# A change to a kernel

A Trainium2 kernel in raw Bass. Each change is traced through the code before it is run; then its result is given, and at the end why.

## The inputs

From the reference program:

~~~python
D_MODEL = 2048
BATCH = 1
SEQ = 256
DEPTH = 1
RET_HEADS = 4
RET_QK_DIM = 64
RET_V_DIM = 128
RET_WIDTH = RET_HEADS * RET_V_DIM
RET_CHUNK = 128
RET_COLS = 2 * RET_HEADS * RET_QK_DIM + 2 * RET_WIDTH
RWKV_HEADS = 8
RWKV_HEAD_DIM = 64
RWKV_WIDTH = RWKV_HEADS * RWKV_HEAD_DIM
RWKV_DECAY_RANK = 96
RWKV_A_RANK = 96
RWKV_GATE_RANK = 256
RWKV_GN_EPS = 64e-5
RWKV_COLS = 3 * RWKV_WIDTH + RWKV_DECAY_RANK + RWKV_A_RANK + RWKV_GATE_RANK
MOBA_HEADS = 8
MOBA_HEAD_DIM = 128
MOBA_WIDTH = MOBA_HEADS * MOBA_HEAD_DIM
MOBA_BLOCK = 256
MOBA_TOPK = 3
MOBA_Q_CHUNK = 32
MOBA_COLS = 3 * MOBA_WIDTH
NEG_INF = -1e30
MIX_WIDTH = RET_WIDTH + RWKV_WIDTH + MOBA_WIDTH
IN_COLS = RET_COLS + RWKV_COLS + MOBA_COLS
D_FF = 5632
CONV_WIDTH = 3
NORM_EPS = 1e-6
D_MIX = D_MODEL
D_FOURIER = D_MIX // 2
N_FOURIER_GROUPS = 4
FOURIER_GROUP = D_FOURIER // N_FOURIER_GROUPS
D_MLSTM = D_MIX - D_FOURIER
N_MLSTM_HEADS = 4
HEAD_V = D_MLSTM // N_MLSTM_HEADS
HEAD_QK = HEAD_V // 2
def setup_inputs(seed=0):
    out = dict(first_inputs(seed))
    for name, value in second_inputs(seed + 1).items():
        if name != "x":
            out[name + "_2"] = value
    return out
def setup_inputs(seed=0):
    import zlib
    import numpy as np
    out = dict(_drawn_inputs(seed))
    spreads = {}
    factors = {'rwkv_w_up': 8.0,
     'rwkv_a0': 8.0,
     'rwkv_k_k': 8.0,
     'rwkv_k_a': 8.0,
     'rwkv_ln_w': 8.0,
     'rwkv_ln_b': 8.0,
     'ffn_conv_b': 8.0,
     'norm_mix': 3.687,
     'norm_ffn': 3.528,
     'norm1_w_2': 8.0,
     'mlstm_norm_w_2': 28.191,
     'norm2_w_2': 8.0,
     'b_conv_2': 8.0,
     'norm_f_w_2': 7.708}
    for name, (base, spread) in spreads.items():
        noise = np.random.default_rng([zlib.crc32(name.encode()), seed]).standard_normal(out[name].shape)
        drawn = base * np.exp(spread * noise) if base else spread * noise
        out[name] = __import__('jax').numpy.asarray(drawn.astype(out[name].dtype))
    for name, factor in factors.items():
        out[name] = (out[name] * factor).astype(out[name].dtype)
    return out
~~~

## The kernel

This version passes the check below. Parts that the changes do not touch are left out, as marked.

~~~python
from contextlib import ExitStack, contextmanager
import numpy as np
import concourse.bass as bass
from concourse import mybir
F32 = mybir.dt.float32
F32R = mybir.dt.float32r
ALU = mybir.AluOpType
ACT = mybir.ActivationFunctionType
AX_X = mybir.AxisListType.X
P = 128
S = 256
D = 2048
KT = D // P
DFF = 5632
NFF = DFF // 512
SLAB = 1024
RING = 4
GS = KT // 2
# ... lines 19 to 21 left out
MIX1 = 13
MIX2 = 8
B1_OUT = MIX1 * GS
B1_UP = B1_OUT + 4 * GS
B1_DOWN = B1_UP + 2 * NFF * GS
DOWN_HALF = NFF * 4
B2 = B1_DOWN + 2 * DOWN_HALF
B2_OUT = B2 + MIX2 * GS
B2_UP = B2_OUT + 4 * GS
B2_DOWN = B2_UP + 2 * NFF * GS
# ... lines 32 to 41 left out
TABS = {}
_at = 0
for _name, _n in [("ident", 128), ("ones", 128), ("blk64", 128), ("strict", 128), ("incl", 128),
                  ("levels", 6 * 128), ("sel", 4), ("id64", 64), ("alibi", 256), ("retdecay", 4 * 256),
                  ("mfwd", 256), ("mbwd", 256), ("tri", 128), ("dft", 1024)]:
    TABS[_name] = (_at, _n)
    _at += _n
NTABS = _at
# ... lines 50 to 57 stand in the diff
LEAVING = (1, 0, 2, 3)
# ... lines 59 to 64 stand in the diff
    assert u < MIX_UNITS1[1] or MIX_UNITS2[0] <= u < MIX_UNITS2[1], u
    return u + 1 if u < MIX_UNITS1[1] else MIX_UNITS1[1] + u + 1 - MIX_UNITS2[0]
def by_pe(u):
    return u < MIX_UNITS1[1] or MIX_UNITS2[0] <= u < MIX_UNITS2[1]
def ada_places(n0, units, spots):
    at = {}
    for u, spot in zip(range(*units), spots):
        first = spots[u - units[0] - 1] + 4 if u > units[0] else spot - 6
        for s in range(2):
            at.setdefault(n0 + first + s, []).append((u, s))
    return at
def lo_signal(n):
    dve = sum((min(n + 1, n1) - n0) // 2 for n0, n1 in ((B1_UP, B2), (B2_UP, N_SLABS)) if n >= n0)
    if n % 2 and (B1_UP <= n < B2 or n >= B2_UP):
        return True, dve
    return False, n + 1 - dve
def lo_per(n, per):
    return per if n < B1_UP or B2 <= n < B2_UP else per // 2
# ... lines 83 to 85 left out
        at, n = TABS[name]
# ... lines 87 to 114 left out
class Count:
    def __init__(self):
        self.n, self.i, self.per, self.last = {}, None, {}, None
# ... lines 118 to 120 left out
        self.last = (sem, v if self.i is None else v + self.per.get(sem, 0) * self.i)
        return sem, 1
    @contextmanager
    def loop(self, eng, count, per):
        before = dict(self.n)
# ... lines 126 to 128 left out
        for sem in set(self.n) | set(per):
            a, b = before.get(sem, 0), self.n.get(sem, 0)
            assert b - a == per.get(sem, 0), (sem, b - a, per.get(sem, 0))
            self.n[sem] = a + (b - a) * count
        self.i, self.per, self.last = None, {}, None
class Semaphores:
    def __init__(self, nc, ctx):
        def new(name):
            return ctx.enter_context(nc.semaphore(name))
        self.w_landed = [new(f"w_landed{q}") for q in range(RING)]
# ... lines 139 to 144 left out
        self.ada_sum = new("ada_sum")
# ... lines 146 to 148 left out
        self.ada_used = new("ada_used")
# ... lines 150 to 214 left out
        self.mix_split = new("mix_split")
# ... lines 216 to 270 left out
        self.x_landed = new("x_landed")
# ... lines 272 to 281 left out
def build(nc, wstream, adastream, x_in, cols_in, conv_in, tabs_in, rw_in, wg_in, out):
    ctx = ExitStack()
    with ctx:
        sem = Semaphores(nc, ctx)
# ... lines 286 to 289 left out
        def sb(name, shape, dt=F32, offset=None):
            size = (int(np.prod(shape[1:])) * 4 + 31) // 32 * 32
            if offset is None:
                offset = base + used[0]
                used[0] += size
                assert used[0] <= total - 64, (name, used[0], total)
            t = nc.alloc_sbuf_tensor_at(name, shape, dt, offset=offset)
            return t, offset
        raw, _ = sb("raw", [P, RING, SLAB])
        whi, _ = sb("whi", [P, RING, SLAB], F32R)
        wlo, _ = sb("wlo", [P, RING, SLAB], F32R)
# ... lines 301 to 372 left out
        def pe_mix1(pe, st, mm, part, spot):
            def group(g, k0=0, k1=GS, kks=(0, 1)):
                assert st["slabs"] == g * GS + k0, (st["slabs"], g, k0)
                st["slabs"] = g * GS + k1 if kks[-1] == 1 else g * GS + k0
# ... lines 377 to 389 left out
            spot()
# ... lines 391 to 399 left out
            spot()
# ... lines 401 to 429 left out
            spot()
# ... lines 431 to 444 left out
            for t in range(4):
# ... lines 446 to 477 left out
                for l in range(1, 6):
# ... lines 479 to 494 left out
                    if l == 2:
                        spot()
# ... lines 497 to 527 left out
                spot()
            for c in range(1, 4):
# ... lines 530 to 534 left out
                for h in range(2):
                    for t in range(4):
                        m = mstate[rows(h), (c - 1) % 2, t, :]
                        ins = mm(bank[4 + h][rows(h), t * 64:t * 64 + 64], m,
                           tiles(0)[rows(h), t, c * 64:c * 64 + 64], True, True)
                        if c == 3 and h and t == 3:
                            ins.then_inc(sem.chain, 1)
                        if c < 3:
# ... lines 543 to 549 stand in the diff
            for b in range(2):
                ins = mm(bank[4 + b], blk64, halves(15)[:, b, :], True, True)
                if b:
                    ins.then_inc(sem.gn_mean, 1)
            spot()
            fill(6)
            pe.wait_ge(sem.yc_sq, 1)
            for b in range(2):
# ... lines 558 to 564 stand in the diff
                o, r, tq = bank[(6, 4, 5, 6)[h]], rows(h % 2), h // 2
                if h == 1:
                    pe.wait_ge(sem.gn_ms, 1)
                if h == 3:
                    spot()
                    fill(6)
                    pe.wait_ge(sem.ret_masked, 1)
                mm(o[:, 0:S], tiles(18)[r, 2 + tq, 0:P], tiles(18)[r, tq, :], True)
# ... lines 573 to 582 left out
            spot()
# ... lines 584 to 621 left out
            fill(8)
            moba_turn(0)
            fill(2)
            spot()
            moba_values(0)
            fill(4)
            moba_scores(1)
            spot()
# ... lines 630 to 635 stand in the diff
                act.wait_ge(sem.slab_used, (g + 1) * GS)
                nc.scalar.activation(page(dst), flat(g % 2), f, scale=scale).then_inc(sem.kept, 1)
            act.wait_ge(sem.mu1_ready, 1)
            for e, g in enumerate(LEAVING):
                his(0, LEFT_AT[e] + 3)
                act.wait_ge(sem.slab_used, LEFT_AT[e])
                for j in range(4):
                    c = 4 * g + j
# ... lines 644 to 760 left out
        def dve_mix1(dve, at, st, tt, ts, stt, unit_rows):
# ... lines 762 to 764 left out
            for e, g in enumerate(LEAVING):
                if e == 3:
                    unit_rows()
# ... lines 768 to 772 left out
            unit_rows()
# ... lines 774 to 785 left out
            unit_rows()
# ... lines 787 to 822 left out
            for t in range(4):
                unit_rows()
# ... lines 825 to 843 left out
                for l in range(1, 6):
# ... lines 845 to 847 left out
                    if l == 3:
                        unit_rows()
# ... lines 850 to 864 left out
            for c in range(1, 4):
                dve.wait_ge(sem.chain, c)
                for h in range(2):
                    r, ps = rows(h), bank[4 + h][rows(h), :].rearrange("p (k t v) -> p k t v", k=2, v=64)
                    y = tiles(15)[r, :, c * 64:c * 64 + 64]
                    if c == 1 and h == 0:
                        dve.wait_ge(sem.y_out, 4)
                    if c < 3:
                        tt(mstate[r, c % 2, :, :], ps[:, 1, :, :], HM[r, :, c, :], ALU.add).then_inc(*at.up(sem.step))
                    tt(y, ps[:, 0, :, :], y, ALU.add).then_inc(*at.up(sem.y_full if c == 3 and h else sem.step))
# ... lines 875 to 884 stand in the diff
            dve.wait_ge(sem.gn_sd, 1)
            V.reciprocal(page(4), page(4)).then_inc(*at.up(sem.step))
            dve.wait_ge(*at.last)
            tt(page(15), page(15), page(4), ALU.mult).then_inc(*at.up(sem.step))
            dve.wait_ge(*at.last)
            for j in range(4):
                y = tiles(15)[:, j, :]
# ... lines 892 to 901 left out
            unit_rows()
# ... lines 903 to 929 left out
            tt(page(13), page(13), page(14), ALU.mult).then_inc(*at.up(sem.step))
            dve.wait_ge(*at.last)
            dve.wait_ge(sem.kept, 3)
            tt(page(13), page(13), page(22), ALU.mult).then_inc(*at.up(sem.ret_out))
            moba_norm(0)
            unit_rows()
            unit_rows()
# ... lines 937 to 942 stand in the diff
                   ALU.subtract).then_inc(*at.up(sem.mix_split))
        MQ, MK, MV, MU, MG, MY, MF = 0, 1, (2, 3), (4, 5), (6, 7), (8, 9), (10, 11)
        ORDER2 = ("q", "k", "v0", "u0", "v1", "u1", "g0", "g1")
        KEPT2 = {"q": MQ, "k": MK, "v0": MV[0], "v1": MV[1], "u0": MU[0], "u1": MU[1], "g0": MG[0], "g1": MG[1]}
        MIXED2 = (MF[0], MF[1], MY[0], MY[1])
        def kept2(name):
            return 9 + ORDER2.index(name) + 1
# ... lines 950 to 962 left out
        floor_ = page(22)[:, 512:1024]
        hsq, hrms = page(13)[:, 0:512], page(13)[:, 512:768]
        mask_f, mask_b = page(20)[:, S:2 * S], page(20)[:, 0:S]
        def pe_mix2(pe, st, mm, part, spot):
            def slot(g, s):
                part(B2 + g * GS, g % 2, 2 * s, 2 * s + 2, "tok" if ORDER2[g][0] in "vu" else None,
                     (sem.h_ready, 12) if g == 0 else None)
# ... lines 970 to 976 stand in the diff
                    pe.wait_ge(sem.kept, kept2("k"))
                    pe.wait_ge(sem.rows_out, 3)
                else:
                    pe.wait_ge(sem.m_out, h)
                for jb in range(2):
                    mm(bank[4][:, jb * S:(jb + 1) * S], tiles(MK)[:, h, jb * P:(jb + 1) * P], tiles(MQ)[:, h, :],
                       jb == 0)
# ... lines 984 to 1080 left out
            head_values(3)
            slot(7, 0)
            head_rms(3)
            slot(7, 1)
            pe.wait_ge(sem.m_out, 4)
            fourier_tokens(1)
            slot(7, 2)
            fourier_channels(1)
# ... lines 1089 to 1094 stand in the diff
            def kept(name):
                g = ORDER2.index(name)
                act.wait_ge(sem.slab_used, B2 + (g + 1) * GS)
                f, scale = (ACT.Sigmoid, 1.0) if name[0] == "g" else (ACT.Copy, P ** -0.5 if name == "q" else 1.0)
                nc.scalar.activation(page(KEPT2[name]), flat(g % 2), f, scale=scale).then_inc(sem.kept, 1)
            def ahead(g, s, n=2):
                n0 = B2 + g * GS + 2 * s + 3
                his(n0, n0 + n)
# ... lines 1103 to 1155 left out
            kept("g0")
# ... lines 1157 to 1171 left out
        def dve_mix2(dve, at, st, tt, ts, stt, unit_rows):
# ... lines 1173 to 1178 left out
            unit_rows()
# ... lines 1180 to 1193 left out
            unit_rows()
# ... lines 1195 to 1217 left out
            unit_rows()
            unit_rows()
            def head(h, s):
# ... lines 1221 to 1244 left out
                    tt(pb1[:, P:S], pb1[:, P:S], pf1, ALU.add).then_inc(*at.up(sem.c_made))
                if s == 3:
                    dve.wait_ge(sem.hsum, h + 1)
                    ts(hrms, bank[5][:, 0:S], 1.0 / S, EPS, ALU.mult, ALU.add).then_inc(*at.up(sem.hms))
                    dve.wait_ge(sem.hsd, h + 1)
                    V.reciprocal(hrms, hrms).then_inc(*at.up(sem.step))
                    dve.wait_ge(*at.last)
                    for t in range(2):
# ... lines 1253 to 1264 stand in the diff
            head(3, 3)
            unit_rows()
            for n in range(2):
                dve.wait_ge(sem.kept, kept2(("g0", "g1")[n]))
                if n == 0:
                    dve.wait_ge(*at.last)
                tt(page(MY[n]), page(MY[n]), page(MG[n]), ALU.mult).then_inc(*at.up(sem.y_gated))
            for k, pg in enumerate(MIXED2):
                dve.wait_ge(sem.mix_hi, 4 + k + 1)
                tt(hlo[:, 4 * k:4 * k + 4, :], tiles(pg), hhi[:, 4 * k:4 * k + 4, :].bitcast(F32),
                   ALU.subtract).then_inc(*at.up(sem.mix_split))
        @block.sync
        def _(sp):
            st = {"unit": 0}
            def slab(n, per=0, i=0):
                if n >= RING:
                    by_dve, v = lo_signal(n - RING)
                    sp.wait_ge(sem.lo2_ready if by_dve else sem.lo_ready, v + lo_per(n - RING, per) * i)
                place = n
                if n < len(TOGETHER):
                    g, k = TOGETHER[n]
                    place = GS * g + k
                sp.dma_start(raw[:, n % RING, :],
                             wstream[bass.ds(place + per * i, 1), :, :].rearrange("a p n -> (a p) n")
                             ).then_inc(sem.w_landed[n % RING], 16)
            def ada(s, per=0, i=0):
                u = st["unit"]
                m = 2 * u + s + 2 * per * i
                if s and by_pe(u - 1):
                    sp.wait_ge(sem.ada_rows, rows_made(u - 1))
                else:
                    sp.wait_ge((sem.ada_used, sem.acc_ready)[s], u + per * i)
                sp.dma_start(ada_raw[:, s, :], adastream[bass.ds(m, 1), :, :].rearrange("a p n -> (a p) n")
                             ).then_inc(sem.ada_landed[s], 16)
                st["unit"] += s
            def mixer(n0, n1, first, units, spots):
                at = ada_places(first, units, spots)
                for n in range(n0, n1):
# ... lines 1303 to 1308 stand in the diff
                def body(n, i=0, per=0):
                    for k in range(size):
                        if k in units:
                            ada(units[k], per_turn if per else 0, i)
                        slab(n + k, per, i)
                body(n0)
                if count > 1:
                    u0 = st["unit"]
                    with sp.Fori(0, count - 1) as i:
                        body(n0 + size, i, size)
                    st["unit"] = u0 + per_turn * (count - 1)
            def down(n0, units):
                for half in range(2):
                    n = n0 + half * DOWN_HALF
                    for k in range(4):
                        slab(n + k)
                    groups(n + 4, 5, {1: 0, 4: 1} if units else {})
            def start_units(u0, u1):
                for u in range(u0, min(u1, START_UNITS)):
                    k = u % START_PAIRS
                    for s in range(2):
                        m = 2 * start_unit_id(u) + s
                        if u >= START_PAIRS:
                            sp.wait_ge((sem.ada_used, sem.ada_rows)[s], u - START_PAIRS + 1)
# ... lines 1333 to 1335 left out
            for k in range(4):
                sp.dma_start(xT[:, 4 * k:4 * k + 4, :], x_in[:, 4 * k:4 * k + 4, :]).then_inc(sem.x_landed, 16)
            sp.dma_start(tabs[:], tabs_in[:, 0:N_KEPT]).then_inc(sem.tabs_landed, 16)
            start_units(0, 2)
            for n in range(RING):
                slab(n)
            start_units(2, 6)
            for i in range(GS):
                for n in range(3 * i + 4, min(3 * i + 7, 3 * GS)):
                    slab(n)
                start_units(2 * i + 6, 2 * i + 8)
            st["unit"] = START_UNITS
            sp.dma_start(conv[:], conv_in).then_inc(sem.conv_landed, 16)
            for dst, name in ((page(19), "retdecay"), (page(20)[:, 0:S], "alibi")):
                a, n = TABS[name]
# ... lines 1351 to 1362 stand in the diff
                slab(B2 + n)
            sp.wait_ge(sem.slab_used, B2)
            a, n = TABS["dft"]
            sp.dma_start(page(19), tabs_in[:, a:a + n]).then_inc(sem.tables2_landed, 16)
# ... lines 1367 to 1373 stand in the diff
            for k in range(4):
                sp.wait_ge(sem.y_ready, k + 1)
                sp.dma_start(out[:, 4 * k:4 * k + 4, :], xT[:, 4 * k:4 * k + 4, :]
                             ).then_inc(sem.out_landed, 16)
            sp.wait_ge(sem.out_landed, 64)
        @block.gpsimd
        def _(pool):
            def stretch(n0, n1, step):
                with pool.Fori(0, (n1 - n0) // RING) as i:
                    for q in range(0, RING, step):
                        pool.wait_ge(sem.hi_ready, n0 + q + 1 + RING * i)
                        nc.gpsimd.tensor_tensor(wlo[:, q, :], raw[:, q, :], whi[:, q, :].bitcast(F32),
                                                     ALU.subtract).then_inc(sem.lo_ready, 1)
            for n0, n1, step in ((0, B1_UP, 1), (B1_UP, B2, 2), (B2, B2_UP, 1), (B2_UP, N_SLABS, 2)):
                stretch(n0, n1, step)
        @block.scalar
        def _(act):
# ... lines 1391 to 1394 left out
            def hi(n, per=0, i=0):
                if n >= N_SLABS:
                    return
                q = n % RING
                act.wait_ge(sem.w_landed[q], 16 * (n // RING + 1) + 16 * (per // RING) * i)
                if n >= RING:
                    act.wait_ge(sem.slab_used, n - RING + 1 + per * i)
                copy(whi[:, q, :], raw[:, q, :]).then_inc(sem.hi_ready, 1)
            next_hi = [0]
            def his(n0, n1):
                for n in range(max(n0, next_hi[0]), n1):
                    hi(n)
                next_hi[0] = max(n1, next_hi[0])
            def square(N, k):
                if N == 0:
                    act.wait_ge(sem.x_landed, 64)
                else:
                    act.wait_ge(sem.x_ready, 4 * (N - 1) + k + 1)
                if k >= 2:
                    act.wait_ge(sem.sq_used, 4 * N + k - 1)
# ... lines 1415 to 1425 left out
            def root(N, squared=0):
                for k in range(squared, 4):
                    square(N, k)
                act.wait_ge(sem.ms_ready, N + 1)
                fn(rstd[:], rstd[:], ACT.Sqrt).then_inc(sem.sd_ready, 1)
                if N == 2:
                    act.wait_ge(sem.ms_ready, 4)
                    fn(rstd2, rstd2, ACT.Sqrt).then_inc(sem.sd_ready, 1)
            def norm(N, hN=None, squared=0, n0=0):
                if N:
                    root(N, squared)
# ... lines 1437 to 1442 left out
            def output(n0, N, hN):
                for g in range(4):
                    his(n0 + g * GS + 3, n0 + (g + 1) * GS + 3)
                    if g > 0:
                        square(N, g - 1)
                norm(N, hN, 3, n0 + 4 * GS)
# ... lines 1449 to 1454 left out
            def ffn(n0, b):
                gb = NFF * b
                more = 2 * GS
                def turn(t, i=None):
                    n1 = n0 + more * t
                    step = 0 if i is None else i
                    for half in range(2):
                        a, z = n1 + half * GS + 3 + (half == 0), n1 + half * GS + 3 + GS
# ... lines 1463 to 1470 left out
                        act.wait_ge(sem.slab_used, n1 + (half + 1) * GS + more * step)
# ... lines 1472 to 1480 left out
                    if i is None:
                        his(n1 + more + 3, n1 + more + 4)
                    else:
                        hi(n1 + more + 3, more, i)
# ... lines 1485 to 1527 left out
            output(B1_OUT, 1, 2)
            ffn(B1_UP, 0)
# ... lines 1530 to 1532 left out
            norm(2, 3, 4, B2)
            act_mix2(act, copy, fn, his)
            output(B2_OUT, 4, 4)
            ffn(B2_UP, 1)
# ... lines 1537 to 1539 left out
        def _(pe):
# ... lines 1541 to 1550 left out
            def slab(n, p, rh, rl, first, last, per=0, i=0, kks=(0, 1)):
                ready(n, per, i)
                q = n % RING
                for kk in kks:
                    for j in range(4):
                        w = slice(kk * 512 + j * P, kk * 512 + (j + 1) * P)
                        ins = product(pair(p)[:, j, :], whi[:, q, w], wlo[:, q, w], rh[:, kk, :], rl[:, kk, :],
                                      first and kk == 0 and j % 2 == 0, last and kk == 1)
                        if kk == 1 and j == 3:
                            ins.then_inc(sem.slab_used, 1)
            def slab_tok(n, p, k, first, last, kks=(0, 1)):
                ready(n)
                q = n % RING
                for kk in kks:
                    w = slice(kk * 512, (kk + 1) * 512)
                    for tb in range(2):
                        t = slice(tb * P, (tb + 1) * P)
                        o = bank[2 * p + tb]
                        mm(o, hhi[:, 2 * k + kk, t], whi[:, q, w], first and kk == 0, False)
# ... lines 1570 to 1573 left out
            def finish(b=0, per=0, i=0):
                pe.wait_ge(sem.acc_ready, st["finished"] + 1 + per * i)
                st["finished"] += 1
                for j in range(2):
                    ins = mm(ffn_sums[:, j:j + 1], acc[:, b, 0, j * P:(j + 1) * P], ones[:, 0:1], j == 0)
                    if j:
                        ins.then_inc(sem.ada_sum, 1)
            def finish_rows(u, b=0):
                pe.wait_ge(sem.acc_ready, u + 1)
                st["finished"] = u + 1
                for j in range(2):
                    c = sums_at + 2 * (start_unit_id(u) if u < START_UNITS else u) + j
                    ins = mm(bank[7][:, c:c + 1], acc[:, b, 0, j * P:(j + 1) * P], tab("sel")[:, 0:1], j == 0)
                    if j:
                        ins.then_inc(sem.ada_sum, 1)
            def ada_half(u, s, place, rows):
                for k in range(8):
# ... lines 1591 to 1594 left out
                    if k == 7:
                        ins.then_inc((sem.ada_used, sem.ada_rows)[s], 1)
            def spot():
                u, (u0, u1), spots = st["unit"], st["units"], st["spots"]
                assert u == u1 or st["slabs"] == spots[u - u0], (u, st["slabs"])
                if u in st["after_taken"]:
                    pe.wait_ge(sem.sums_taken, st["after_taken"][u])
                if u > u0:
                    finish_rows(u - 1)
                if u == u1:
                    return
                for s in range(2):
                    pe.wait_ge(sem.ada_landed[s], 16 * (u - START_UNITS + 1))
                    ada_half(u, s, ada_raw[:, s, :], bank[7])
                st["unit"] += 1
            def part(n0, p, k0, k1, form=None, h_at=None, kks=(0, 1)):
                if k0 == 0 and kks[0] == 0 and st["free"][p]:
                    pe.wait_ge(*st["free"][p])
                for k in range(k0, k1):
                    if h_at and k % 2 == 0:
                        pe.wait_ge(h_at[0], h_at[1] + k // 2 + 1)
                    if form == "tok":
                        slab_tok(n0 + k, p, k, k == 0, k == GS - 1, kks)
                    else:
                        slab(n0 + k, p, hhi[:, 2 * k:2 * k + 2, :], hlo[:, 2 * k:2 * k + 2, :],
                             k == 0, k == GS - 1, kks=kks)
            def sums(N, k):
                pe.wait_ge(sem.sq_ready, 4 * N + k + 1)
                for j in range(4):
                    ins = mm(bank[6 if N else 0][:, 0:S], ones, tiles(13 + k % 2)[:, j, :], k == 0 and j == 0,
                       k == 3 and j == 3)
                    if j == 3:
                        ins.then_inc(sem.sq_used, 1)
            def sums2(k):
                for n in range(2):
                    pe.wait_ge(sem.sq_ready, 8 + 2 * k + n + 1)
                    for j in range(4):
                        ins = mm(bank[6][:, n * S:(n + 1) * S], ones, tiles((13, 11)[n] + k % 2)[:, j, :],
# ... lines 1633 to 1651 stand in the diff
                done = 0
                gb = NFF * b
                def body(t, i, per, units):
                    for half in range(2):
                        p = 1 - half
                        free = (sem.free_val, sem.free_gate)[half]
                        if i is None and t == 0:
                            pe.wait_ge(*st["free"][p])
                        else:
                            pe.wait_ge(free, gb + t + (0 if i is None else i))
                        for k in range(GS):
                            if i is None and t == 0 and half == 0 and k % 2 == 0:
                                pe.wait_ge(sem.h_ready, h0 + k // 2 + 1)
                            slab(n0 + 2 * GS * t + half * GS + k, p, hhi[:, 2 * k:2 * k + 2, :],
                                 hlo[:, 2 * k:2 * k + 2, :], k == 0, k == GS - 1, 2 * GS * per, 0 if i is None else i)
                        if half < units:
                            finish(0, units * per, 0 if i is None else i)
                for turns, units in segments:
                    if done == 0:
                        body(0, None, 0, units)
                        done, turns = 1, turns - 1
                    before = st["finished"]
                    with pe.Fori(0, turns) as i:
                        body(done, i, 1, units)
                    st["finished"] = before + units * turns
                    done += turns
            def down(n0, b, N, x0, units):
                def sums_of(k):
                    if b == 0:
                        sums2(k)
                    else:
                        sums(N, k)
                for half in range(2):
                    pa, pb = ((1, 0), (2, 1))[half]
                    kk0 = NFF * half
                    def chunk(kk, per=0, i=0, first=False, last=False):
                        pe.wait_ge(sem.gs_lo, 2 * NFF * b + kk + 1 + (per // 4) * i)
                        for g, p in enumerate((pa, pb)):
                            if first and half == 0:
                                pe.wait_ge((sem.free_gate, sem.free_val)[p], NFF * (b + 1))
                            if first and half == 1 and p == 1:
                                pe.wait_ge(sem.x_ready, x0 + 1)
                            for k in range(2):
                                slab(n0 + 4 * kk + 2 * g + k, p, gshi[:, kk % 2, 2 * k:2 * k + 2, :],
                                     gslo[:, kk % 2, 2 * k:2 * k + 2, :], first and k == 0, last and k == 1,
                                     per, i)
                    chunk(kk0, first=True)
                    before = st["finished"]
                    with pe.Fori(0, 4) as i:
                        for s in range(2):
                            chunk(kk0 + 1 + s, 8, i)
                        if units:
                            finish(0, 1, i)
                    if units:
# ... lines 1706 to 1711 left out
                    if units:
                        finish()
# ... lines 1714 to 1730 left out
            start_pair(0)
            start_sums(0)
            for n, (g, i) in enumerate(TOGETHER):
                if n % 3 == 0:
                    if i + 1 < GS:
                        pe.wait_ge(sem.sums_taken, i + 1)
                        start_pair(i + 1)
                    pe.wait_ge(sem.h_ready, i + 1)
# ... lines 1739 to 1753 stand in the diff
        def _(dve):
            at = Count()
            V = nc.vector
            st = {"unit": 0}
            def tt(o, a, b, op_):
                return V.tensor_tensor(o, a, b, op_)
            def ts(o, a, s1, s2, op0, op1=ALU.bypass):
                if s2 is None:
# ... lines 1762 to 1765 left out
            def modulation(u, static=True, per=0, i=0):
                dve.wait_ge(sem.ada_sum, u + 1 + per * i)
                s = bass.ds(2 * u + 2 * per * i, 2) if per else slice(2 * u, 2 * u + 2)
                b = bass.ds(COLS["bada"] + 2 * u + 2 * per * i, 2) if per else \
                    slice(COLS["bada"] + 2 * u, COLS["bada"] + 2 * u + 2)
                tt(modc[:, s], ffn_sums, cols[:, b], ALU.add).then_inc(*at.up(sem.step))
            def rows(u, b=0):
                dve.wait_ge(sem.ada_rows, rows_made(u))
                if u > 1:
                    dve.wait_ge(sem.ada_sum, u - (u < START_UNITS))
                V.tensor_copy(acc[:, b, 0, :], bank[6 + u % 2 if u < START_UNITS else 7][:, 0:256]
                              ).then_inc(*at.up(sem.acc_ready))
            def taken(u0, u1):
                tt(modc[:, 2 * u0:2 * u1], bank[7][:, sums_at + 2 * u0:sums_at + 2 * u1],
                   col("bada", 2 * u0, 2 * (u1 - u0)), ALU.add).then_inc(*at.up(sem.sums_taken))
            def sums_of(i):
                return bank[7][:, i * 256:(i + 1) * 256]
            def products(kts, src, base, c0, used_at=None):
                marks = st["marks"]
                for kt in kts:
# ... lines 1786 to 1788 left out
                    signal = sem.ada_used if kt == used_at else sem.step
# ... lines 1790 to 1802 left out
                k0 = 8 * s + 4 * h
                products(range(k0, k0 + 4), ada_raw[:, s, :], 8 * s, 16 if u >= 48 else 0, 7)
                if s and h:
                    merge(0)
            def chunk(s, u, per=0, i=0):
                for h in range(2):
                    piece(s, h, u, per, i)
# ... lines 1810 to 1816 stand in the diff
            def unit_rows():
                u = st["spot"]
                st["spot"] += 1
                if u > st["unit"]:
                    rows(u - 1)
            def norm(N):
                dve.wait_ge(sem.sq_used, 4 * (N + 1))
                ts(rstd[:], bank[6 if N else 0][:, 0:S], 1.0 / D, EPS, ALU.mult, ALU.add).then_inc(*at.up(sem.ms_ready))
                dve.wait_ge(sem.sd_ready, N + 1)
# ... lines 1826 to 1844 left out
            def modulated(N, hN, gain, u0, up_at=None):
                shift, scale = u0, u0 + 16
                stt(colA[:], modc[:, scale:scale + 16], 1.0, col(gain, 0, 16), ALU.add, ALU.mult).then_inc(*at.up(sem.step))
                if N == 2:
# ... lines 1849 to 1851 left out
                elif N:
                    norm(N)
                dve.wait_ge(*at.last)
                split = []
                for k in range(4):
# ... lines 1857 to 1859 left out
                    tt(u, xT[:, 4 * k:4 * k + 4, :], rstd4(rstd2 if N == 2 else None), ALU.mult).then_inc(*at.up(sem.step))
# ... lines 1861 to 1879 left out
            def residual(n_used, p, k, gate, signal=sem.x_ready):
                dve.wait_ge(sem.slab_used, n_used)
                for j in range(4):
                    c = 4 * k + j
                    stt(xT[:, c, :], pair(p)[:, j, :], modc[:, gate + c:gate + c + 1], xT[:, c, :],
                        ALU.mult, ALU.add).then_inc(*at.up(signal if j == 3 else sem.step))
            def lo2(n, per=0, i=0):
                if n % 2 == 0 or n in split_ahead:
                    return
                q = n % RING
# ... lines 1890 to 1892 left out
            def los(n0, n1):
                for n in range(n0, n1):
# ... lines 1895 to 1902 left out
            def ffn(n0, b, segments):
                done = 0
                for turns, units, own in segments:
                    u0 = st["unit"]
                    first, last = done == 0, done == NFF - 1
                    with at.loop(dve, turns, {sem.lo2_ready: GS - first, sem.gs_lo: 2 * last, sem.cw_ready: 1, sem.free_val: 1, sem.free_gate: 1,
                                                sem.g_made: 1, sem.acc_ready: units, sem.ada_used: units,
                                                sem.step: own}) as i:
                        n1 = n0 + 2 * GS * done
                        for half in range(2):
                            if half == 0:
                                V.tensor_copy(cw[:].rearrange("p (a c) -> p a c", a=1),
                                                   conv[:, b, bass.ds(done + i, 1), :]).then_inc(*at.up(sem.cw_ready))
                            has = half < units
                            uu = u0 + half
                            lo_at = n1 + half * GS + 3
                            def quarter_unit(s, h):
                                if has:
                                    piece(s, h, uu, units, i)
# ... lines 1922 to 1928 stand in the diff
                                quarter_unit(0, 0)
                            lo2(lo_at + 2, 2 * GS, i)
                            if half == 0:
                                quarter_unit(0, 0)
                            quarter_unit(0, 1)
                            lo2(lo_at + 4, 2 * GS, i)
                            quarter_unit(1, 0)
# ... lines 1936 to 1953 left out
                        lo2(n1 + 2 * GS + 3, 2 * GS, i)
# ... lines 1955 to 1957 left out
                    st["unit"] = u0 + units * turns
                    done += turns
                split_ahead.append(n0 + 2 * GS * NFF + 3)
            def down(n0, b, gate, x0, units, own):
                def gs(kk, per=0, i=0):
                    gs_lo(b, kk, per, i)
                for half in range(2):
                    kk0 = NFF * half
                    if half == 1:
                        residual(n0 + 4 * NFF, 1, 0, gate)
# ... lines 1968 to 1970 left out
                    if half == 1:
                        residual(n0 + 4 * NFF, 0, 1, gate)
                    u0 = st["unit"]
                    with at.loop(dve, 4, {sem.gs_lo: 2, sem.lo2_ready: 4, sem.acc_ready: units, sem.ada_used: units,
                                              sem.step: own}) as i:
                        n1 = n0 + 4 * kk0
                        gs(kk0 + 2, 2, i)
                        for c in range(4):
                            lo2(n1 + 4 + 3 + c, 8, i)
                        if units:
                            modulation(u0 - 1, per=1, i=i)
# ... lines 1982 to 1984 left out
                        for c in range(2):
                            lo2(n1 + 8 + 3 + c, 8, i)
                        if units:
                            chunk(1, u0, 1, i)
                        for c in range(2, 4):
                            lo2(n1 + 8 + 3 + c, 8, i)
                    st["unit"] = u0 + 4 * units
                    gs(kk0 + 10)
                    los(n0 + 4 * (kk0 + 9) + 3, n0 + 4 * (kk0 + 9) + 7)
                    if units:
                        unit()
# ... lines 1996 to 1999 left out
                for k, p in enumerate((2, 1)):
                    residual(n0 + 8 * NFF, p, 2 + k, gate)
# ... lines 2002 to 2007 left out
            for i in range(GS):
# ... lines 2009 to 2016 left out
                dve.wait_ge(sem.ada_sum, 2 * i + 2)
# ... lines 2018 to 2023 left out
                dve.wait_ge(*at.last)
                for j in range(2):
                    c = 2 * i + j
                    ts(u[:, j, :], u[:, j, :], colA[:, c:c + 1], modc[:, c:c + 1],
                       ALU.mult, ALU.add).then_inc(*at.up(sem.u_ready if j else sem.step))
                dve.wait_ge(sem.h_hi, i + 1)
                tt(hlo[:, two, :], u, hhi[:, two, :].bitcast(F32), ALU.subtract).then_inc(*at.up(sem.h_ready))
# ... lines 2031 to 2051 stand in the diff
            dve.wait_ge(*at.last)
            modulated(2, 3, "norm1", 96)
            dve.wait_ge(*at.last)
            scaled("norm_final", sem.x_ready)
            st["spot"] = st["unit"]
            dve.wait_ge(sem.ada_sum, st["unit"])
            u = st["unit"] - 1
# ... lines 2059 to 2072 stand in the diff
            dve.wait_ge(*at.last)
            down(B2_DOWN, 1, 96 + 80, 16, 0, 0)
            dve.wait_ge(*at.last)
            norm(5)
            scaled("norm_f", sem.y_ready)
def _slabs(w):
    k, n = w.shape
    return w.reshape(k // 256, 2, P, n // 512, 512).transpose(3, 0, 2, 1, 4).reshape(-1, P, SLAB)
# ... lines 2081 to 2095 left out
def lay_out(inp):
# ... lines 2097 to 2108 left out
    assert wstream.shape[0] == N_SLABS
    ada = np.concatenate([_ada(g["w_ada"][0]), _ada(g["w_ada_2"])])
# ... lines 2111 to 2128 left out
    arrays = {"wstream": wstream, "adastream": ada, "x_in": x, "cols_in": cols, "conv_in": convs,
# ... lines 2130 to 2142 left out
~~~

## The check

Each version is built for the chip and then run in the instruction-level simulator with its race detector on. The run must end, and the outputs must be finite and agree with the reference within bounds. A version can fail by a data race, a semaphore race, a deadlock, NaN or inf, wrong values, a read of memory that it has not written, or a refusal by the build. The simulator fills memory that was never written with NaN and refuses most reads of bytes that still belong to an earlier tile. The race detector takes semaphore waits and drains, with what follows from them, as order. Queue order serves between TensorE's matmuls and transposes, except in the row-tile case below; on another engine it does not order a compute instruction's write after an earlier compute instruction's read, whatever the distance. It also counts as data races, when nothing orders them, two engines on one PSUM bank and 32-partition quadrant, reads included; two matmuls from different row tiles of one tiling mode into one bank and quadrant; and two Pool instructions in which different Q7 cores both read or both write the same 16 partitions, the cores being counted from each operand's start partition. A wait on an engine's compute instruction covers its earlier compute instructions. Most reads of SBUF or PSUM bytes last written under another tensor's name are refused, padding included.

## Change 1, to the kernel above

~~~diff
--- before.py
+++ after.py
@@ -50,8 +50,9 @@
 N_KEPT = TABS["id64"][0] + TABS["id64"][1]
 START_UNITS = 16
 START_PAIRS = 4
-SPOTS1 = (32, 36, 40, 44, 48, 52, 56, 60, 64, 68, 72, 75, 78, 80, 83, 86, 93, 98, 100, 112, 116, 120, 124, 128)
-SPOTS2 = (12, 16, 20, 24, 28, 32, 36, 40, 44, 48, 52, 56, 64, 72, 80, 88)
+SPOTS1 = (32, 36, 40, 44, 48, 52, 56, 60, 64, 68, 72, 75, 80, 86, 93, 98, 100)
+SPOTS2 = (12, 16, 20, 24, 32, 40, 48, 56, 64)
+OUT_UNITS = 7
 MIX_UNITS1 = (START_UNITS, START_UNITS + len(SPOTS1))
 MIX_UNITS2 = (72, 72 + len(SPOTS2))
 TOGETHER = [(g, i) for i in range(GS) for g in ((0, 1, 2) if i < GS - 1 else (1, 0, 2))]
@@ -59,6 +60,12 @@
 LEFT_AT = [TOGETHER.index((g, GS - 1)) + 1 for g in LEAVING[:3]] + [4 * GS]
 def start_unit_id(u):
     return u // 2 + START_UNITS // 2 * (u % 2)
+def out_places(n0, first):
+    at = {}
+    for k in range(OUT_UNITS):
+        for s in range(2):
+            at[n0 + k // 2 * GS + (4 + s if k % 2 == 0 else GS + 2 * s)] = (first + k, s)
+    return at
 def pair_of(g):
     return (0, 1, 2, 1)[g] if g < 4 else g % 2
 def rows_made(u):
@@ -543,7 +550,7 @@
                             ins = mm(bank[4 + h][rows(h), S + t * 64:S + t * 64 + 64], FT[rows(h), t, c, :], m, True, True)
                             if h and t == 3:
                                 ins.then_inc(sem.chain, 1)
-                if c > 1:
+                if c == 2:
                     spot()
                 fill((6, 6, 4)[c - 1])
             pe.wait_ge(sem.y_full, 1)
@@ -558,7 +565,6 @@
                 ins = mm(bank[4 + b], blk64, halves(4)[:, b, :], True, True)
                 if b:
                     ins.then_inc(sem.gn_var, 1)
-            spot()
             fill(6)
             pe.wait_ge(sem.kept, 3)
             for h in range(4):
@@ -630,6 +636,7 @@
             fill(4)
             moba_turn(1)
             fill(4)
+            spot()
             moba_values(1)
         def act_mix1(act, copy, fn, his):
             def kept(g, dst, f=ACT.Copy, scale=1.0):
@@ -875,10 +882,10 @@
                 if c < 3:
                     dve.wait_ge(*at.last)
                     decayed(c, mstate[:, c % 2, :, :])
-                unit_rows()
+                if c != 2:
+                    unit_rows()
             dve.wait_ge(sem.gn_mean, 1)
             stt(page(15), flat(2), -1.0 / 64, page(15), ALU.mult, ALU.add).then_inc(*at.up(sem.yc))
-            unit_rows()
             dve.wait_ge(sem.gn_var, 1)
             ts(page(4), flat(2), 1.0 / 64, 64e-5, ALU.mult, ALU.add).then_inc(*at.up(sem.gn_ms))
             unit_rows()
@@ -937,6 +944,7 @@
             dve.wait_ge(sem.mo_out, 1)
             moba_bias(1)
             moba_norm(1)
+            unit_rows()
             for k, pg in enumerate(MIXED1):
                 dve.wait_ge(sem.mix_hi, k + 1)
                 tt(hlo[:, 4 * k:4 * k + 4, :], tiles(pg), hhi[:, 4 * k:4 * k + 4, :].bitcast(F32),
@@ -970,7 +978,7 @@
                 if s == 3:
                     st["free"][g % 2] = (sem.kept, 10 + g)
                 st["slabs"] = GS * g + 2 * s + 2
-                if g and (s == 3 or s == 1 and g < 7):
+                if st["slabs"] in SPOTS2:
                     spot()
             def head_scores(h):
                 if h == 0:
@@ -1089,6 +1097,7 @@
             fourier_tokens(2)
             slot(7, 3)
             fourier_channels(2)
+            spot()
             fourier_tokens(3)
             fourier_channels(3)
         def act_mix2(act, copy, fn, his):
@@ -1253,12 +1262,10 @@
                         stt(tiles(MY[h // 2])[:, 2 * (h % 2) + t, :], bank[4][:, t * S:(t + 1) * S],
                             col("mlstm_norm", 2 * h + t), hrms, ALU.mult, ALU.mult).then_inc(*at.up(sem.m_out if t else sem.step))
             for h in range(3):
-                unit_rows()
                 head(h, 0)
                 head(h, 1)
                 unit_rows()
                 head(h, 3)
-            unit_rows()
             head(3, 0)
             head(3, 1)
             unit_rows()
@@ -1303,6 +1310,12 @@
                     for u, s in at.get(n, ()):
                         assert u == st["unit"]
                         ada(s)
+                    slab(n)
+            def out_slabs(n0, n1, at):
+                for n in range(n0, n1):
+                    if n in at:
+                        assert at[n] == (st["unit"], at[n][1])
+                        ada(at[n][1])
                     slab(n)
             def groups(n0, count, units, size=GS):
                 per_turn = sum(units.values())
@@ -1351,12 +1364,14 @@
                 sp.dma_start(dst, tabs_in[:, a:a + n]).then_inc(sem.tables1_landed, 16)
             sp.dma_start(page(21), rw_in[:, 0, :]).then_inc(sem.tables1_landed, 16)
             sp.dma_start(page(22), rw_in[:, 1, :]).then_inc(sem.tables1_landed, 16)
-            mixer(3 * GS, B1_OUT + GS, 0, MIX_UNITS1, SPOTS1)
+            mixer(3 * GS, B1_OUT, 0, MIX_UNITS1, SPOTS1)
+            at_out = out_places(B1_OUT, MIX_UNITS1[1])
+            out_slabs(B1_OUT, B1_OUT + GS, at_out)
             sp.wait_ge(sem.mix_split, 4)
             for k in range(4):
                 sp.dma_start(xT[:, 4 * k:4 * k + 4, :], x_in[:, 4 * k:4 * k + 4, :]
                              ).then_inc(sem.x_landed, 16)
-            mixer(B1_OUT + GS, B1_UP, 0, MIX_UNITS1, SPOTS1)
+            out_slabs(B1_OUT + GS, B1_UP, at_out)
             groups(B1_UP, NFF, {3: 0, 6: 1, GS + 3: 0, GS + 6: 1}, 2 * GS)
             down(B1_DOWN, True)
             for n in range(RING):
@@ -1367,7 +1382,8 @@
             a = TABS["mfwd"][0]
             sp.dma_start(page(20)[:, 0:640], tabs_in[:, a:a + 640]).then_inc(sem.tables2_landed, 16)
             sp.dma_start(small[:], wg_in).then_inc(sem.tables2_landed, 16)
-            mixer(B2 + RING, B2_UP, B2, MIX_UNITS2, SPOTS2)
+            mixer(B2 + RING, B2_OUT, B2, MIX_UNITS2, SPOTS2)
+            out_slabs(B2_OUT, B2_UP, out_places(B2_OUT, MIX_UNITS2[1]))
             groups(B2_UP, 8, {2: 0, 5: 1}, 2 * GS)
             groups(B2_UP + 16 * GS, NFF - 8, {}, 2 * GS)
             down(B2_DOWN, False)
@@ -1633,19 +1649,17 @@
                                  k == 0 and j == 0 and n == 0, k == 3 and j == 3)
                         if j == 3:
                             ins.then_inc(sem.sq_used, 1)
-            def output(n0, g0, N, x0, h_at, mid):
+            def output(n0, g0, N, x0, h_at):
                 for g in range(4):
                     p = (g0 + g) % 2
                     part(n0 + g * GS, p, 0, 4, h_at=h_at if g == 0 else None)
                     if g >= 2:
                         sums(N, g - 2)
-                    if mid and g in (1, 2):
-                        st["slabs"] = (g0 + g) * GS + 4
-                        spot()
+                    finish()
                     part(n0 + g * GS, p, 4, GS, h_at=h_at if g == 0 else None)
                     st["free"][p] = (sem.x_ready, x0 + g + 1)
-                    st["slabs"] = (g0 + g + 1) * GS
-                    spot()
+                    if g < 3:
+                        finish()
                 sums(N, 2)
                 sums(N, 3)
             def up(n0, b, h0, segments):
@@ -1739,15 +1753,15 @@
                 if n % 3 == 1 and i + 1 < GS:
                     start_sums(i + 1)
                 slab(n, pair_of(g), hhi[:, 2 * i:2 * i + 2, :], hlo[:, 2 * i:2 * i + 2, :], i == 0, i == GS - 1)
-            st.update(unit=MIX_UNITS1[0], units=MIX_UNITS1, spots=SPOTS1, slabs=3 * GS, after_taken={MIX_UNITS1[0]: 8, 35: 9})
+            st.update(unit=MIX_UNITS1[0], units=MIX_UNITS1, spots=SPOTS1, slabs=3 * GS, after_taken={MIX_UNITS1[0]: 8})
             pe_mix1(pe, st, mm, part, spot)
-            output(B1_OUT, MIX1, 1, 0, (sem.mix_split, 0), True)
+            output(B1_OUT, MIX1, 1, 0, (sem.mix_split, 0))
             up(B1_UP, 0, 8, [(NFF, 2)])
             down(B1_DOWN, 0, 2, 4, True)
             st["free"] = {0: (sem.x_ready, 8), 1: (sem.x_ready, 8)}
-            st.update(unit=MIX_UNITS2[0], units=MIX_UNITS2, spots=SPOTS2, slabs=0, after_taken={MIX_UNITS2[0]: 11})
+            st.update(unit=MIX_UNITS2[0], units=MIX_UNITS2, spots=SPOTS2, slabs=0, after_taken={MIX_UNITS2[0]: 10})
             pe_mix2(pe, st, mm, part, spot)
-            output(B2_OUT, MIX2, 4, 12, (sem.mix_split, 4), False)
+            output(B2_OUT, MIX2, 4, 12, (sem.mix_split, 4))
             up(B2_UP, 1, 16, [(8, 1), (3, 0)])
             down(B2_DOWN, 1, 5, 16, False)
         @block.vector
@@ -1810,7 +1824,8 @@
             def unit():
                 u = st["unit"]
                 st["unit"] += 1
-                modulation(u - 1)
+                if not by_pe(u - 1):
+                    modulation(u - 1)
                 st["marks"] = {0: at.last, 1: at.last}
                 chunk(0, u)
                 chunk(1, u)
@@ -1922,7 +1937,7 @@
                             if half == 1:
                                 lo2(lo_at, 2 * GS, i)
                             if has:
-                                if not by_pe(uu - 1):
+                                if uu - 1 not in (MIX_UNITS1[1] + OUT_UNITS - 1, MIX_UNITS2[1] + OUT_UNITS - 1):
                                     modulation(uu - 1, per=units, i=i)
                                 st["marks"] = {0: at.last, 1: at.last}
                             if half == 1:
@@ -2031,21 +2046,22 @@
                 split.append(at.last)
             st.update(unit=MIX_UNITS1[0], spot=MIX_UNITS1[0])
             dve_mix1(dve, at, st, tt, ts, stt, unit_rows)
-            for g in range(4):
-                if g in (1, 2):
-                    unit_rows()
-                unit_rows()
-                if g == 0:
-                    dve.wait_ge(sem.ada_sum, 24)
-                    taken(16, 24)
-                    dve.wait_ge(*at.last)
-                    dve.wait_ge(sem.x_landed, 128)
-                residual(B1_OUT + (g + 1) * GS, (MIX1 + g) % 2, g, 32)
+            def output(n0, g0, units, gate):
+                dve.wait_ge(sem.ada_sum, units[1])
+                taken(*units)
+                dve.wait_ge(*at.last)
+                st["unit"] = at.n[sem.ada_used] = units[1]
+                for g in range(4):
+                    for k in range(2 if g < 3 else 1):
+                        unit()
+                    if g == 3:
+                        modulation(st["unit"] - 1)
+                    if g == 0 and n0 == B1_OUT:
+                        dve.wait_ge(sem.x_landed, 128)
+                    residual(n0 + (g + 1) * GS, (g0 + g) % 2, g, gate)
+            output(B1_OUT, MIX1, MIX_UNITS1, 32)
             los(B1_UP, B1_UP + 3)
-            dve.wait_ge(sem.ada_sum, MIX_UNITS1[1])
-            taken(24, MIX_UNITS1[1])
-            dve.wait_ge(*at.last)
-            st["unit"] = at.n[sem.ada_used] = MIX_UNITS1[1]
+            dve.wait_ge(*at.last)
             modulated(1, 2, "norm_ffn", 48, B1_UP)
             ffn(B1_UP, 0, [(1, 2, 45), (3, 2, 46), (NFF - 5, 2, 46), (1, 2, 46)])
             down(B1_DOWN, 0, 80, 4, 1, 16)
@@ -2059,14 +2075,9 @@
             V.memset(bank[7][:, 0:256], 0.0).then_inc(*at.up(sem.step))
             tt(modc[:, 2 * u:2 * u + 2], ffn_sums, col("bada", 2 * u, 2), ALU.add).then_inc(*at.up(sem.sums_taken))
             dve_mix2(dve, at, st, tt, ts, stt, unit_rows)
-            for g in range(4):
-                unit_rows()
-                residual(B2_OUT + (g + 1) * GS, (MIX2 + g) % 2, g, 96 + 32)
+            output(B2_OUT, MIX2, MIX_UNITS2, 96 + 32)
             los(B2_UP, B2_UP + 3)
-            dve.wait_ge(sem.ada_sum, MIX_UNITS2[1])
-            taken(*MIX_UNITS2)
-            dve.wait_ge(*at.last)
-            st["unit"] = at.n[sem.ada_used] = MIX_UNITS2[1]
+            dve.wait_ge(*at.last)
             modulated(4, 4, "norm2", 96 + 48, B2_UP)
             ffn(B2_UP, 1, [(1, 1, 29), (7, 1, 30), (NFF - 9, 0, 14), (1, 0, 14)])
             modulation(st["unit"] - 1)
~~~

### Trace

**Step 1: the diff in order.**
- Constants: `SPOTS1` goes from 24 entries to 17, `SPOTS2` from 16 to 9, and `OUT_UNITS = 7` is new. `MIX_UNITS1` becomes (16, 33) and `MIX_UNITS2` becomes (72, 81).
- `out_places` is a new map from slab to (unit, half).
- `pe_mix1`: `if c > 1` becomes `c == 2`, the spot after `gn_var` goes, and a spot before `moba_values(1)` is added.
- `dve_mix1`: `unit_rows` is skipped at c == 2, the one after `yc` goes, and one is added after `moba_norm(1)`.
- `pe_mix2`: spots fall where `st["slabs"] in SPOTS2`, and one is added after `fourier_channels(2)`.
- `dve_mix2`: the `unit_rows` at the head of the `h` loop and the one before `head(3, 0)` go.
- SP: `out_slabs` fetches units 33..39 and 81..87.
- PE `output`: `finish()` replaces `spot()`, using `acc_ready`, `ada_sum` and `ffn_sums`.
- `after_taken`: unit 35 goes, and unit 72 needs 10 in place of 11.
- DVE: `unit` gains a `by_pe` test, the ffn skip test changes, and a new `output` runs `taken`, seven `unit()` calls and the residuals.

**Step 2: unit totals.** 16 + 17 = 33 and 33 + 7 = 40, as before. 72 + 9 = 81 and 81 + 7 = 88, as before. `sums_taken` counts 8 from the start, 1 from `taken(16, 33)` and 1 from the line before mix2, so 10 matches `after_taken`.

**Step 3: does mix1 have matching calls on PE and DVE?** PE spots are 3 singles, 8 from the `t` loop, c == 2, `gn_mean`, h == 3, the one at line 583, two in the MoBA part and the new one. That makes 18: 17 units plus the closing `finish_rows(32)`.
DVE calls are 3, then 8, c = 1 and c = 3, the one after `gn_ms`, the one at line 902, two after `moba_norm(0)` and the new one, also 18. The first does nothing because `u > st["unit"]` is false. The others make rows 16..32.
The slab values also fit: the 12th to 17th spots expect 75, 80, 86, 93, 98, 100, which are the old values at the kept places. Mix1 balances.

**Step 4: can the mix1 pairing block?** PE spot i waits for DVE call i, and call i waits for PE spot i-1. Spot 12 is at c = 2 and call 12 follows c = 1. Spot 13 follows `gn_mean` and call 13 ends c = 3. Spot 14 at h = 3 follows `gn_ms`, and call 14 comes just after `gn_ms`. Spot 16 and call 16 keep their old pairing. Spot 18 precedes `moba_values(1)` and call 18 follows `moba_norm(1)`. No cycle shows in the printed order.

**Step 5: SP places in mix1 and the first output.** For unit 32, `first` is 98 + 4, so slabs 102 and 103, inside 104. Slab 102 needs only the low part of slab 98, so spot 100 gets its data.
Output places are 108, 109; 112, 114; 116, 117; 120, 122; 124, 125; 128, 130; 132, 133. `ada(33, 0)` waits for `ada_used` 33 and `ada(33, 1)` for `ada_rows` 33, both given by PE at spot 100. `ada(34, 1)` waits for `acc_ready` 34 from the DVE unit. Each half is refilled after its last reader.

**Step 6: the first output on PE and DVE.** DVE waits `ada_sum` 33, runs `taken(16, 33)`, then unit 33 raises `acc_ready` to 34. PE's first `finish()` after slab 107 waits for 34 and raises `ada_sum` to 34.
`modulation(33)` waits for that before unit 34 overwrites `acc`. The second `finish()` waits for 35, which covers the earlier read of `ffn_sums`.
The middle trip, g = 1, uses 36 and 37. The last, g = 3, uses 40, and `modulation(39)` waits for `ada_sum` 40. Finishes are 2 + 2 + 2 + 1 = 7, equal to the units.
ACT's `square(1, 0)` waits only for `x_ready` 1, from the residual after unit 34. No cycle is seen. The declaration of `ffn_sums` is left out, so its bank cannot be placed against `bank[6]`.

**Step 7: ffn entry.** The skip tests name units 39 and 87, the last ones the `output` functions modulate. The step counts 45/46 and 29/30 still fit.

**Step 8: does mix2 balance?** PE: `st["slabs"]` takes 12, 16, 20, 24, 32, 40, 48, 56 and 64, giving 9 spots for units 72..80. The spot after `fourier_channels(2)` is the tenth, where `u == u1` and `finish_rows(80)` runs.
DVE: top-level calls at lines 1179, 1194, 1218 and 1219 make 4. The loop `for h in range(3)` keeps one each, 3 more. One follows `head(3, 1)` and one follows `head(3, 3)`. The total is 9.

**Step 9: could a left-out line hold the tenth call?** Before the change the same count gives 4 + 6 + 1 + 1 + 1 = 13, plus 4 in the output, so 17. Sixteen units need exactly 17 calls, because the first does nothing. A further call would run `rows(88)` and wait for an `ada_rows` value that PE never supplies in that phase. Since that version passes, no extra call is hidden. The change removes 4 from DVE and 4 from PE in mix2, but then adds one only to PE.

**Step 10: values at the end of mix2.** `st["spot"] = st["unit"]` starts at 72. Call 2 makes rows(72) and call 9, with u = 80, makes rows(79), so `acc_ready` stands at 80. Unit 80's row is computed by PE at slab 64 and never copied.
PE's tenth spot runs `pe.wait_ge(sem.acc_ready, u + 1)` with u = 80, so it needs 81. The next DVE raise is the first `unit()` in `output(B2_OUT, ...)`, but that function opens with `dve.wait_ge(sem.ada_sum, units[1])`, needing 81. `ada_sum` becomes 81 only after PE passes that very wait.
PE also still owes `fourier_tokens(3)` and `fourier_channels(3)`, so DVE may stop even earlier on a wait for them. Either way the cycle is closed.

**Step 11: forecast.** The first block's new fetches and finishes are closed by `acc_ready`/`ada_sum`. The second block lacks one `unit_rows()`, so PE waits for `acc_ready` 81 while DVE cannot raise it. This happens on every schedule, and no printed build assertion compares these counts. A deadlock is expected; the unseen bank of `ffn_sums` is only a lesser doubt.

Verdict before the run: it deadlocks (chance of passing: 4 in 100).

### Result

The version deadlocked.

~~~text
DeadlockException: Deadlock detected!
simulate(): machine quiescent with 28 timeline(s) still parked — deadlock:
  core 0 I-1227: parked on SemWait { wait: SyncWait { sync_type: semaphore, id: 182, ant_name: Some("lo_ready"), wait_mode: sem_ge_imm, wait_value: Some(336), wait_reg: None }, receive_overhead_ns: 0 }
  core 0 I-12573: parked on SemWait { wait: SyncWait { sync_type: semaphore, id: 117, ant_name: Some("acc_ready"), wait_mode: sem_ge_imm, wait_value: Some(81), wait_reg: None }, receive_overhead_ns: 29 }
  core 0 I-18275: parked on SemWait { wait: SyncWait { sync_type: semaphore, id: 187, ant_name: Some("mix_hi"), wait_mode: sem_ge_imm, wait_value: Some(5), wait_reg: None }, receive_overhead_ns: 7 }
  core 0 I-2035: parked on SemWait { wait: SyncWait { sync_type: semaphore, id: 166, ant_name: Some("hi_ready"), wait_mode: sem_ge_reg, wait_value: None, wait_reg: Some("Pool_tmp_2032") }, receive_overhead_ns: 35 }
[cut]
~~~

## Trying a fix

Steps 8 to 10 found this fault: the parked `acc_ready` 81 is PE's tenth spot, and `mix_hi` 5 is DVE's first `MIXED2` wait. The tenth `unit_rows()` must precede that wait, since PE still owes the last Fourier products; after `y_gated` it matches mix1's placement.

~~~diff
--- before.py
+++ after.py
@@ -1277,4 +1277,5 @@
                     dve.wait_ge(*at.last)
                 tt(page(MY[n]), page(MY[n]), page(MG[n]), ALU.mult).then_inc(*at.up(sem.y_gated))
+            unit_rows()
             for k, pg in enumerate(MIXED2):
                 dve.wait_ge(sem.mix_hi, 4 + k + 1)
~~~

The added call has u = 81 and runs `rows(80)`. Its waits are met by PE's ninth spot, at slab 64: `ada_rows` for unit 80 and `ada_sum` 80. It raises `acc_ready` to 81, so PE can finish unit 80 and DVE's `ada_sum` 81 wait can end. The second `output` then counts from 81. That stretch has not run yet, and the unseen bank of `ffn_sums` remains a risk, though the first block's output ran without a reported race. Chance of passing: 85 in 100.

The patched version passed the check.

The run confirms that the missing tenth call was the fault and that the second `output` runs to its end; the patched version was not run on a chip. The patch cures the cycle and gives up no part of the change. By the printed lines the call could also stand before the `y_gated` loop. That the `mix_hi` 5 wait needs the Fourier products PE still owes rests on left-out lines.

## Why change 1 failed

The rule is the code's: a semaphore wait needs an increment that can happen without it. Each row copy by `unit_rows()` supplies the increment that the next PE spot waits for, and the closing spot needs one too. Before the change, DVE made 13 calls in the second mixer and 4 in its output part, 17 for 16 units, so the closing spot had its copy. A chip would hang too; the Trainium skill on debugging hangs lists unsatisfiable semaphore waits as a cause (not run).

The trace in hindsight. The trace's verdict was right. Step 8 decided it by its counts, and step 10 by the value reached. One detail is false: in step 9 a further call would not end in a wait, since `rows_made(88)` fails its own `assert` and the build stops; that still rules out a hidden call. Step 10's remark that "DVE may stop even earlier" fits the parked `mix_hi` wait. The patched version adds one call and nothing else, so the bank of `ffn_sums`, open in step 6, raises no fault in the simulator. Step 4's pairing of the 18th spot rested partly on left-out lines, and that pass bears it out.

To carry over. When a change moves paired handshake calls between two engines, count the calls on both sides for each phase, the closing call that only finishes the last unit included, and compare the reached semaphore value with the last wait.
